# A change to a kernel

A Trainium2 kernel in raw Bass. Each change is traced through the code before it is run; then its result is given, and at the end why.

## The inputs

From the reference program:

~~~python
D_MODEL = 1024
BATCH = 1
SEQ = 512
DEPTH = 1
DEC_BATCH = 8
DEC_SEQ = 16
PAST_LEN = 512
CHUNK = 64
Q_BLOCK = 128
MIX_WIDTH = D_MODEL
SB_HEADS = 8
SB_HEAD_DIM = MIX_WIDTH // 2 // SB_HEADS
SB_WIDTH = SB_HEADS * SB_HEAD_DIM
MLA_HEADS = 8
MLA_NOPE_DIM = 64
MLA_ROPE_DIM = 32
MLA_V_DIM = (MIX_WIDTH - SB_WIDTH) // MLA_HEADS
MLA_WIDTH = MLA_HEADS * MLA_V_DIM
MLA_Q_RANK = 384
MLA_KV_RANK = 256
MLA_QK_DIM = MLA_NOPE_DIM + MLA_ROPE_DIM
MLA_SCALE = MLA_QK_DIM ** -0.5
ROPE_BASE = 10000.0
IN_SPLITS = (SB_WIDTH, 2 * SB_WIDTH, 3 * SB_WIDTH,
             3 * SB_WIDTH + MLA_Q_RANK, 3 * SB_WIDTH + MLA_Q_RANK + MLA_KV_RANK)
IN_WIDTH = 3 * SB_WIDTH + MLA_Q_RANK + MLA_KV_RANK + MLA_ROPE_DIM
PEER_HEADS = 8
PEER_N_KEYS = 128
PEER_N_EXPERTS = PEER_N_KEYS * PEER_N_KEYS
PEER_KEY_DIM = 256
PEER_HALF = PEER_KEY_DIM // 2
PEER_TOPK = 16
PEER_TOKEN_BLOCK = 256
ADA_SCALE = 0.5
NORM_EPS = 1e-6
kernel_name = 'sb_mla_peer_streaming_encoder_step'
def setup_inputs(seed: int = 0) -> dict:
    key = jax.random.key(seed)
    ks = iter(jax.random.split(key, 40))
    f32 = jnp.float32
    def nrm(shape, scale):
        return jax.random.normal(next(ks), shape, f32) * scale
    def gain(shape):
        return 1.0 + 0.02 * jax.random.normal(next(ks), shape, f32)
    L, D = DEPTH, D_MODEL
    return {
        'x_prompt': nrm((BATCH, SEQ, D), 1.0),
        'x_sample': nrm((DEC_BATCH, DEC_SEQ, D), 1.0),
        'c_prompt': nrm((BATCH, D), 1.0),
        'c_sample': nrm((DEC_BATCH, D), 1.0),
        'cache_sb_k': nrm((L, DEC_BATCH, PAST_LEN, SB_HEADS, SB_HEAD_DIM), 1.0),
        'cache_sb_v': nrm((L, DEC_BATCH, PAST_LEN, SB_HEADS, SB_HEAD_DIM), 1.0),
        'cache_mla_ckv': nrm((L, DEC_BATCH, PAST_LEN, MLA_KV_RANK), 1.0),
        'cache_mla_krope': nrm((L, DEC_BATCH, PAST_LEN, MLA_ROPE_DIM), 1.0),
        'w_ada': nrm((L, D, 6 * D), ADA_SCALE * D ** -0.5),
        'b_ada': nrm((L, 6 * D), 0.01),
        'g_mix_pre': gain((L, D)),
        'g_mix_post': gain((L, D)),
        'g_ffn_pre': gain((L, D)),
        'g_ffn_post': gain((L, D)),
        'w_in': nrm((L, D, IN_WIDTH), D ** -0.5),
        'g_q_lat': gain((L, MLA_Q_RANK)),
        'g_kv_lat': gain((L, MLA_KV_RANK)),
        'w_uq': nrm((L, MLA_Q_RANK, MLA_HEADS * MLA_QK_DIM), MLA_Q_RANK ** -0.5),
        'w_uk': nrm((L, MLA_KV_RANK, MLA_HEADS, MLA_NOPE_DIM), MLA_KV_RANK ** -0.5),
        'w_uv': nrm((L, MLA_KV_RANK, MLA_HEADS, MLA_V_DIM), MLA_KV_RANK ** -0.5),
        'g_sb_out': gain((L, SB_WIDTH)),
        'g_mla_out': gain((L, MLA_WIDTH)),
        'w_out': nrm((L, MIX_WIDTH, D), MIX_WIDTH ** -0.5),
        'w_peer_q': nrm((L, D, PEER_HEADS * PEER_KEY_DIM), D ** -0.5),
        'sub_keys_1': nrm((L, PEER_N_KEYS, PEER_HALF), PEER_HALF ** -0.5),
        'sub_keys_2': nrm((L, PEER_N_KEYS, PEER_HALF), PEER_HALF ** -0.5),
        'u_experts': nrm((L, PEER_N_EXPERTS, D), D ** -0.5),
        'v_experts': nrm((L, PEER_N_EXPERTS, D), 1.0),
    }
def setup_inputs(seed=0):
    import zlib
    import numpy as np
    out = dict(_drawn_inputs(seed))
    spreads = {}
    factors = {'g_ffn_post': 8.0, 'g_q_lat': 2.751}
    for name, (base, spread) in spreads.items():
        noise = np.random.default_rng([zlib.crc32(name.encode()), seed]).standard_normal(out[name].shape)
        drawn = base * np.exp(spread * noise) if base else spread * noise
        out[name] = jnp.asarray(drawn.astype(out[name].dtype))
    for name, factor in factors.items():
        out[name] = (out[name] * factor).astype(out[name].dtype)
    return out
~~~

## The kernel

This version passes the check below. Parts that the changes do not touch are left out, as marked.

~~~python
import itertools
import math
from contextlib import ExitStack
import numpy as np
import concourse.bass as bass
from concourse import mybir
F32 = mybir.dt.float32
U32 = mybir.dt.uint32
BF16 = mybir.dt.bfloat16
F32R = mybir.dt.float32r
ALU = mybir.AluOpType
ACT = mybir.ActivationFunctionType
AX_X = mybir.AxisListType.X
P = 128
D = 1024
KD = D // P
SEQ = 512
NSEQ = 8
STEP = 16
PAST = 512
KEYS = PAST + STEP
N = SEQ + NSEQ * STEP
NT = N // P
PT = SEQ // P
# ... lines 25 to 27 left out
DN = DT * P
CHUNK = 64
H = 8
HD = 64
SBW = H * HD
QR = 384
KVR = 256
ROPE = 32
RH = ROPE // 2
QK = HD + ROPE
LAT = QR + KVR + ROPE
INW = 3 * SBW + LAT
NKEYS = 128
TOPK = 16
NEXP = NKEYS * NKEYS
# ... lines 43 to 48 left out
WIDE = 96
# ... lines 50 to 71 left out
        at, n = CCOL[name]
# ... lines 73 to 92 left out
    def __init__(self, eng, sem, at=0):
        self.eng, self.sem, self.n = eng, sem, at
# ... lines 95 to 98 left out
    def wait(self, n=None):
# ... lines 100 to 107 left out
        mine = {}
# ... lines 109 to 116 left out
        PS = ctx.enter_context(nc.psum_tensor("PS", [P, 8, 512], F32))
        const = sb("const", 0, [P, NCONST])
        C = {k: const[:, a:a + n] for k, (a, n) in CCOL.items()}
        ident = C["ident"]
# ... lines 121 to 134 left out
def phase_condition_and_project(nc, A, env):
    sb, sem, PS, ident = (env[k] for k in ("sb", "sem", "PS", "ident"))
    const, vecT, adaT, coef, stat, cT, x, hT = (env[k] for k in ("const", "vecT", "adaT", "coef", "stat", "cT", "x", "hT"))
    GROUPS = [(SBW, SBW), (2 * SBW, SBW), (3 * SBW, LAT // 2), (3 * SBW + LAT // 2, LAT // 2), (0, SBW)]
    NG = len(GROUPS)
# ... lines 140 to 152 left out
    qT = sb("qT", 26, [P, SBW // P, N])
    kT = sb("kT", 36, [P, SBW // P, N])
# ... lines 155 to 167 left out
    q_psum, q_ready = sem("q_psum"), sem("q_ready")
# ... lines 169 to 242 left out
            def keys(t):
                act.wait_ge(tok_psum[0], t + 1)
                if t >= 2:
                    act.wait_ge(sbk_out[t % 2], 16 * (t // 2))
                    act.wait_ge(kT_psum, t - 1)
                act.activation(ktok[t % 2][:], PS[:, t % 2, :], ACT.Copy).then_inc(tok_ready[0], 1)
# ... lines 249 to 306 left out
            def turn(t):
                pe.wait_ge(xn_ready, t + 1)
                for b in range(2):
                    if t >= 2:
                        pe.wait_ge(hT_ready, 2 * (t - 2) + b + 1)
                    for j in range(4):
                        k = 4 * b + j
                        mm = pe.transpose(PS[:, 4 + 2 * (t % 2) + b, j * P:(j + 1) * P], xn[t % 2][:, k * P:(k + 1) * P], ident)
                    mm.then_inc(xT_psum, 1)
# ... lines 316 to 431 left out
        dst = out[:, cols, t * P:(t + 1) * P]
        src = psum.rearrange("p (k n) -> p k n", k=4)
        s, h = (v[:, cols, 0:1].broadcast_to((P, 4, P)) for v in (scale, shift))
    else:
        dst = out[:, cols, t * P:(t + 1) * P].rearrange("p k (s q) -> p k s q", q=STEP)
        src = psum.rearrange("p (k s q) -> p k s q", k=4, q=STEP)
# ... lines 438 to 442 left out
    sb, sem, PS, C, ident = (env[k] for k in ("sb", "sem", "PS", "C", "ident"))
    vecT, stat, lat, junk, qT = (env[k] for k in ("vecT", "stat", "lat", "junk", "qT"))
    CQ, CK = QR // P, KVR // P
    wuq = sb("wuq", 135, [P, CQ, H * QK])
    wuk = sb("wuk", 144, [P, CK, H * HD])
    wuv = sb("wuv", 148, [P, CK, H * HD])
# ... lines 449 to 451 left out
    ckvT = sb("ckvT", 74, [P, CK, N])
    qmT = sb("qmT", 79, [QK, H, N])
    kmT = sb("kmT", 99, [QK, H, SEQ])
    vm = sb("vm", 115, [P, PT, SBW])
    krT = sb("krT", 123, [QK, P])
# ... lines 457 to 460 left out
    qabsT = sb("qabsT", 18, [P, CK, H, P])
# ... lines 462 to 564 left out
            def queries(t):
                pe.wait_ge(rot_ready, t + 1)
                for b in range(2):
                    if t:
                        pe.wait_ge(qm_ready[b], t)
                    for j in range(4):
                        h = 4 * b + j
                        mm = pe.transpose(PS[0:QK, 4 + b, j * P:(j + 1) * P], qtok[t % 2][:, h * QK:(h + 1) * QK], ident)
                    mm.then_inc(qm_psum, 1)
# ... lines 574 to 660 left out
def phase_prompt_attention(nc, A, env):
    sb, sem, PS, C, ident = (env[k] for k in ("sb", "sem", "PS", "C", "ident"))
    stat, qT, kT, vt, qmT, kmT, vm = (env[k] for k in ("stat", "qT", "kT", "vt", "qmT", "kmT", "vm"))
    osT = sb("osT", 135, [P, SBW // P, N])
    omT = sb("omT", 145, [P, SBW // P, N])
    KBLK = PAST // P
    cache = {"kc": [sb("kc0", 46, [P, KBLK, SBW]), sb("kc1", 99, [P, KBLK, SBW])],
             "vc": [sb("vc0", 54, [P, KBLK, SBW]), sb("vc1", 107, [P, KBLK, SBW])],
             "cc": [sb("cc0", 62, [P, KBLK, KVR]), sb("cc1", 115, [P, KBLK, KVR])],
             "kr": [sb("kr0", 201, [P, KBLK, QK]), sb("kr1", 119, [P, KBLK, QK])],
             "vnew": [sb("vnew0", 155, [P, SBW]), sb("vnew1", 131.5, [P, SBW])],
             "cnew": [sb("cnew0", 157, [P, KVR]), sb("cnew1", 133.5, [P, KVR])]}
    cache.update({n: [nc.alloc_semaphore(f"{n}{i}") for i in range(2)] for n in ("kc_in", "vc_in", "cc_in", "kr_in", "new_in")})
    wuv, wuv_in = sb("wuv_again", 203, [P, KVR // P, SBW]), nc.alloc_semaphore("wuv_again_in")
    zeroed = sem("pa_zeroed")
    env["env"].update(osT=osT, omT=omT, cache=cache, wuv_again=wuv, wuv_again_in=wuv_in)
    t1 = sb("t1", 189, [P, 2, SEQ])
    t2 = sb("t2", 193, [P, 2, SEQ])
    pr = sb("pr", 197, [P, 2, SEQ])
    aT = sb("aT", 10, [P, 2, PT, P])
    pT = sb("pT", 14, [P, 2, PT, P])
# ... lines 682 to 689 left out
    S = {n: sem("pa_" + n) for n in names}
    ROUNDS = [(i, hp) for i in range(PT) for hp in range(H // 2)]
    R = len(ROUNDS)
# ... lines 693 to 695 left out
    with nc.Block() as block:
# ... lines 697 to 714 left out
        def _(act):
            def softplus(r):
# ... lines 717 to 727 left out
            def softmax(r):
                w = W(r)
                act.wait_ge(S["s_bias"], r + 1)
                if r:
                    act.wait_ge(S["mT_psum"], r)
                for j in range(2):
                    act.activation(pr[:, j, 0:w], PS[:, 2 + j, 0:w], ACT.Exp, bias=peak[:, j:j + 1], scale=MLA_SCALE,
                                   accum_out=total[:, j:j + 1]).then_inc(S["p_exp"], 1)
# ... lines 736 to 758 left out
        def _(pe):
            def sb_scores(r):
# ... lines 761 to 763 left out
                for j in range(2):
                    own = slice(j * HD, (j + 1) * HD)
# ... lines 766 to 786 left out
            def values(r, v, wT, need, free, bank, done):
# ... lines 788 to 821 left out
        def _(dve):
# ... lines 823 to 827 left out
                dve.tensor_reduce(peak, PS[:, 2:4, 0:w], AX_X, ALU.max).then_inc(S["s_peak"], 1)
                dve.wait_ge(S["s_peak"], r + 1)
                dve.tensor_scalar(peak, peak, -MLA_SCALE, None, ALU.mult).then_inc(S["s_bias"], 1)
# ... lines 831 to 836 left out
            def weights(r):
# ... lines 838 to 843 left out
                    dve.tensor_scalar(pr[:, j, 0:w], pr[:, j, 0:w], inverse[:, j:j + 1], None, ALU.mult).then_inc(S["p_ready"], 1)
# ... lines 845 to 851 left out
                dve.tensor_copy(osT[:, hp, i * P:(i + 1) * P], PS[:, 6, 0:P]).then_inc(S["os_out"], 1)
            weights(0)
            for r, (i, hp) in enumerate(ROUNDS):
# ... lines 855 to 857 left out
                last = w - 1
                for j in range(2):
                    n = 2 * r + j
                    rev = (lambda b: b[:, j, last::-1])
                    dve.wait_ge(S["soft"], n + 1)
                    dve.tensor_tensor_scan(rev(t2), C["ones"][:, 0:1].broadcast_to((P, w)), rev(t1), 0.0, ALU.mult, ALU.add).then_inc(S["tail"], 1)
                    dve.wait_ge(S["tail"], n + 1)
                    dve.tensor_tensor(t2[:, j, 0:w], PS[:, j, 0:w], t2[:, j, 0:w], ALU.subtract).then_inc(S["logit"], 1)
                transposed(r, pT, "mT_psum", "mT1", "om_psum")
                if r:
                    attended(r - 1)
                if r + 1 < R:
                    weights(r + 1)
                transposed(r, aT, "aT_psum", "aT1", "os_psum")
            attended(R - 1)
            dve.wait_ge(S["ada_psum"], 2 * R)
            dve.tensor_tensor(adaT[:, 2 * KD:NM, :], rest.rearrange("p (m c) -> p m c", c=NC_),
                              vecT[:, 2 * KD:NM].unsqueeze(2).broadcast_to((P, NREST, NC_)), ALU.add).then_inc(S["ada_ready"], 1)
            dve.wait_ge(S["ada_ready"], 1)
            dve.tensor_scalar(coef[:, 1], adaT[:, SC2:SC2 + KD, :], 1.0, None, ALU.add).then_inc(S["coef_step"], 1)
            dve.wait_ge(S["coef_step"], 1)
            g = VROW["g_ffn_pre"]
            dve.tensor_tensor(coef[:, 1], coef[:, 1], vecT[:, g:g + KD].unsqueeze(2).broadcast_to((P, KD, NC_)), ALU.mult
                              ).then_inc(S["coef_step"], 1)
def load_sample(sp, A, cache, b, e, part):
    if part == "keys":
        sp.dma_start(cache["kc"][e][:], A["cache_sb_k"][0, b].rearrange("(k p) h d -> p k (h d)", p=P)).then_inc(cache["kc_in"][e], 16)
        sp.dma_start(cache["kr"][e][:, :, HD:QK], A["cache_mla_krope"][0, b].rearrange("(k p) c -> p k c", p=P)).then_inc(cache["kr_in"][e], 16)
    elif part == "latents":
        sp.dma_start(cache["cc"][e][:], A["cache_mla_ckv"][0, b].rearrange("(k p) c -> p k c", p=P)).then_inc(cache["cc_in"][e], 16)
        sp.dma_start(cache["cnew"][e][0:STEP, :], A["ckv_s"][0, b]).then_inc(cache["new_in"][e], 16)
    else:
        sp.dma_start(cache["vc"][e][:], A["cache_sb_v"][0, b].rearrange("(k p) h d -> p k (h d)", p=P)).then_inc(cache["vc_in"][e], 16)
        sp.dma_start(cache["vnew"][e][0:STEP, :], A["sbv_s"][0, b].rearrange("q h d -> q (h d)")).then_inc(cache["new_in"][e], 16)
def phase_sample_attention(nc, A, env):
# ... lines 893 to 901 stand in the diff
    latT = sb("latT", 66, [P, CK, PAST])
    rotT = sb("rotT", 70, [QK, PAST])
    OWNERS = P // CQ
    qblk = sb("qblk", 72, [P, CQ, OWNERS])
    knew = sb("knew", 72.5, [P, CQ, STEP])
    ov = sb("ov", 134.5, [P, P])
    qabs = sb("qabs", 120.5, [P, CK, P])
    qrot = sb("qrot", 121.5, [QK, P])
    olatT = sb("olatT", 123.5, [P, CK, H, P])
    t1, t2, pr = sb("st1", 189, [P, KEYS]), sb("st2", 191.25, [P, KEYS]), sb("spr", 193.5, [P, KEYS])
# ... lines 912 to 1175 stand in the diff
    CW = SBW // P
    wout = sb("wout", 155, [P, KD, D])
    wq = [sb(f"wq{k}", 66 + 8 * k, [P, NQ * P]) for k in range(KD)]
    y = [sb(f"y{i}", 187 + 4 * i, [P, D]) for i in range(2)]
    gated = sb("gated", 130, [P, 2, KD, NC_])
    skey_raw = sb("skey_raw", 133, [P, 2, P])
    per_query = sb("per_query", 46, [P, 2, KD, P])
    xn = [sb(f"xm{i}", 195 + 4 * i, [P, D]) for i in range(2)]
    sq = sb("sq", 187, [P, 2 * CW, N])
    junk = sb("mjunk", 203, [P, D])[:]
    gmix, gffn = sb("gmix", 10, [P, 2, D]), sb("gffn", 18, [P, 2, D])
    env["env"].update(gffn=gffn, wq=wq, skey_raw=skey_raw)
    names = ("squared scaled ss_psum g_var g_sqrt g_rstd oa_psum ob_psum ya_ready y_ready y_sq y_var y_sqrt y_rstd "
             "gated row_psum row_ready mixed x1_ready x_sq x_var x_sqrt x_rstd xn_ready xT_psum h_ready step").split()
    S = {n: sem("mg_" + n) for n in names}
    wout_in = [sem(f"mg_wout_in{k}") for k in range(2)]
    wq_in = nc.alloc_semaphore("wq_in")
    sk_in, q_psum = nc.alloc_semaphore("sub_keys_in"), nc.alloc_semaphore("peer_q_psum")
# ... lines 1194 to 1196 left out
    groups = ((osT, "g_sb_out"), (omT, "g_mla_out"))
    with nc.Block() as block:
# ... lines 1199 to 1213 left out
        def _(act):
            for g, (o, _) in enumerate(groups):
# ... lines 1216 to 1245 left out
        def _(pe):
            pe.wait_ge(S["gated"], 4)
            for i in range(4):
                if i >= 2:
                    pe.wait_ge(S["row_ready"], i - 1)
                for k in range(KD):
                    per_token = gated[:, i // 2, k, 0:1].broadcast_to((P, P)) if i % 2 == 0 else per_query[:, i // 2, k, :]
                    bank = (6 if i % 2 == 0 else 4) + k // 4
# ... lines 1254 to 1277 left out
            def turn(t):
                pe.wait_ge(S["xn_ready"], t + 1)
                if t == 0:
                    pe.wait_ge(S["row_ready"], 4)
                for b in range(2):
                    if t >= 2:
                        pe.wait_ge(S["h_ready"], 2 * (t - 2) + b + 1)
                    for j in range(4):
                        k = 4 * b + j
                        mm = pe.transpose(PS[:, 4 + 2 * (t % 2) + b, j * P:(j + 1) * P], xn[t % 2][:, k * P:(k + 1) * P], ident)
                    mm.then_inc(S["xT_psum"], 1)
# ... lines 1289 to 1351 left out
def phase_keys(nc, A, env):
    sb, sem, PS, C, ident = (env[k] for k in ("sb", "sem", "PS", "C", "ident"))
# ... lines 1354 to 1357 left out
    SHORT = TOPK // 2
# ... lines 1359 to 1376 left out
    place, work = sb("place", 148, [P, H * TOPK]), sb("work", 148.5, [P, 2, H * TOPK])
# ... lines 1378 to 1387 left out
    parity = [sb(f"parity{i}", at, [P, 2, H * TOPK]) for i, at in enumerate((159, 181))]
# ... lines 1389 to 1401 left out
    S = {n: sem("pk_" + n) for n in names}
# ... lines 1403 to 1445 left out
            def queries(t, g):
                act.wait_ge(S["q_psum"], t * (NQ // 4) + g + 1)
                if t >= 2:
                    act.wait_ge(S["s_psum"], 4 * (t - 1))
                act.activation(qp[t % 2][:, 4 * g:4 * g + 4, :], PS[:, g % 2, :].rearrange("p (m n) -> p m n", m=4), ACT.Copy
                               ).then_inc(S["q_ready"], 1)
# ... lines 1452 to 1683 left out
PARTS = 4
# ... lines 1685 to 1688 left out
QUAD = 4
# ... lines 1690 to 1693 left out
    flat = A["gates"].rearrange("b p c n -> (b p c n)")[0:NEXP * DN]
# ... lines 1695 to 1710 left out
def phase_gates(nc, A, env):
    sb, sem, PS, C, sel = (env[k] for k in ("sb", "sem", "PS", "C", "sel"))
# ... lines 1713 to 1719 left out
    rows = [sb(f"rows{i}", at, [P, D]) for i, at in enumerate((62, 203, 10, 177, 181, 185, 189, 193, 197))]
    v_in = [nc.alloc_semaphore(f"v_in{i}") for i in range(2)]
    row_in = [nc.alloc_semaphore(f"row_in{i}") for i in range(len(rows))]
# ... lines 1723 to 1729 left out
    S = {n: sem("gt_" + n) for n in "marked hot_ready weighed hot_used table_ready early".split()}
# ... lines 1731 to 1737 left out
    def loop(eng, body, edge=None):
# ... lines 1739 to 1796 left out
            def body(n, g, e, at, token, last):
                pe.wait_ge(S["hot_ready"], n + 1)
                pe.wait_ge(S["weighed"], n + 1)
                pe.wait_ge(S["table_ready"], n + 1)
                for j in range(G):
                    mm = pe.matmul(PS[:, g, j * NKEYS:(j + 1) * NKEYS], second[g][:, j, :], first[g][:, j, :], start=True, stop=True)
                mm.then_inc(S["hot_used"], 1)
# ... lines 1804 to 1816 left out
            def body(n, g, e, at, token, last):
                if not last:
                    weigh(n + 1, (g + 1) % G, token + G)
                act.wait_ge(S["hot_used"], n + G + 1)
                act.activation(stage[e][:, :, bass.ds(at, G)], PS[:, g, :].rearrange("p (n i) -> p i n", n=G),
                               ACT.Copy).then_inc(S["table_ready"], 1)
            weigh(0, 0, 0)
            loop(act, body, edge)
def phase_experts(nc, A, env):
    sb, sem, PS, ident = (env[k] for k in ("sb", "sem", "PS", "ident"))
    x, h, u, gffn, stat, ahead = (env[k] for k in ("x", "h", "u", "gffn", "stat", "ahead"))
    eidx, egate, htok, vraw, rows, v_in, row_in, steps = (env[k] for k in ("eidx", "egate", "htok", "vraw", "rows", "v_in", "row_in", "steps"))
    NCH = NEXP // P
# ... lines 1830 to 1841 left out
    R = len(rows)
# ... lines 1843 to 1848 left out
    S = {n: sem("ex_" + n) for n in names}
# ... lines 1850 to 1854 left out
    PER = len(steps) // NCH
# ... lines 1856 to 2002 left out
            def turn(i, q, b, first, first_of_all=False):
                if b == 0 and q % PAIR == 0 and not (first and q < QUAD):
                    pe.wait_ge(u_in[q // PAIR % UP], i * 16 + (16 * (q // QUAD) - 16 * QA))
                if not first_of_all:
                    pe.wait_ge(S["uT_lo"], i * (2 * QUAD) + (2 * q + b - 2 * KA))
                for j in range(4):
                    k = 4 * b + j
                    mm = pe.transpose(PS[:, 0, j * P:(j + 1) * P], u[q // PAIR % UP][:, q % PAIR, k * P:(k + 1) * P], ident)
                mm.then_inc(S["uT_psum"], 1)
# ... lines 2012 to 2131 left out
def declare(nc, arrays):
# ... lines 2133 to 2138 left out
    dram["gates"] = nc.dram_tensor("gates", (N // TB, NKEYS, NKEYS, TB), F32).ap()
# ... lines 2140 to 2150 left out
~~~

## The check

Each version is built for the chip and then run in the instruction-level simulator with its race detector on. The run must end, and the outputs must be finite and agree with the reference within bounds. A version can fail by a data race, a semaphore race, a deadlock, NaN or inf, wrong values, a read of memory that it has not written, or a refusal by the build. The simulator fills memory that was never written with NaN and refuses most reads of bytes that still belong to an earlier tile. The race detector takes semaphore waits and drains, with what follows from them, as order. Queue order serves between TensorE's matmuls and transposes, except in the row-tile case below; on another engine it does not order a compute instruction's write after an earlier compute instruction's read, whatever the distance. It also counts as data races, when nothing orders them, two engines on one PSUM bank and 32-partition quadrant, reads included; two matmuls from different row tiles of one tiling mode into one bank and quadrant; and two Pool instructions in which different Q7 cores both read or both write the same 16 partitions, the cores being counted from each operand's start partition. A wait on an engine's compute instruction covers its earlier compute instructions. Most reads of SBUF or PSUM bytes last written under another tensor's name are refused, padding included.

## Change 1, to the kernel above

~~~diff
--- before.py
+++ after.py
@@ -893,9 +893,18 @@
     sb, sem, PS, C, ident = (env[k] for k in ("sb", "sem", "PS", "C", "ident"))
     stat, qT, kT, qmT, ckvT, krT, qabsT, osT, omT = (env[k] for k in ("stat", "qT", "kT", "qmT", "ckvT", "krT", "qabsT", "osT", "omT"))
     KBLK, CQ, CK = PAST // P, SBW // P, KVR // P
+    LAST = NSEQ - 1
     flat = PS[:].rearrange("p b n -> p (b n)")
-    z, s = flat[:, 0:KEYS], flat[:, 1024:1024 + KEYS]
-    s_new = flat[:, 1024 + PAST:1024 + PAST + WIDE]
+    B0, B1, B2, B3 = 2, 3, 4, 5
+    z, z_new = flat[:, 0:KEYS], slice(PAST, PAST + WIDE)
+    s, s_past, s_new = flat[:, 6 * 512:6 * 512 + KEYS], flat[:, 6 * 512:7 * 512], flat[:, 7 * 512:7 * 512 + WIDE]
+    def p_new(j):
+        return PS[0:STEP, 7 if j == LAST else 1, P:2 * P]
+    def a_new(last):
+        return PS[0:STEP, 1 if last else 7, P:2 * P]
+    def ov_bank(last):
+        return B2 if last else 0
+    ol_ps = 2 * P
     cache = env["cache"]
     kc, vc, cc, kr, vnew, cnew = (cache[k] for k in ("kc", "vc", "cc", "kr", "vnew", "cnew"))
     keyT = sb("keyT", 10, [P, CQ, PAST])
@@ -912,264 +921,318 @@
     aT, pT = sb("saT", 196, [P, KBLK + 1, P]), sb("spT", 198.5, [P, KBLK + 1, P])
     wuv, wuv_in = env["wuv_again"], env["wuv_again_in"]
     peak, total, inverse = stat[:, 3, 0:1], stat[:, 4, 0:1], stat[:, 5, 0:1]
-    names = ("zeroed qblk_ready q_ready z_psum s_psum z_abs soft1 soft2 soft tail logit a_ready s_peak s_bias "
-             "p_exp p_inv p_ready turned turn0 turn1 ol_psum ol_out ov_psum ov_out os_psum os_out om_psum om_out").split()
+    names = ("blk_zero cache_zero own_zero qblk_ready q_ready z_psum s_psum z_abs soft1 soft2 soft tail logit a_ready s_peak s_bias "
+             "p_exp p_inv p_ready key_turned lat_turned p_turned a_turned out0 out1 out2 out3 pn_out an_out "
+             "ol_psum ol_out ov_psum ov_out os_psum os_out om_psum om_out").split()
     S = {n: sem("sa_" + n) for n in names}
     IN = cache
-    turn = [S["turn0"], S["turn1"]]
-    KV, OWN = CQ + CK + 1, 4
-    PER = OWN + KV
-    def new_cols(b, step=STEP):
-        return bass.ds(SEQ + b * step, step)
+    def at(j, per, more):
+        return per * j + more if isinstance(j, int) else j[0] * (2 * per) + (per * (1 + j[1]) + more)
+    def new_cols(j, more=0, base=SEQ):
+        return bass.ds(at(j, STEP, more * STEP + base), STEP)
+    def side(j):
+        return j % 2 if isinstance(j, int) else 1 - j[1]
+    def loaded(j, more, per=16):
+        if isinstance(j, int):
+            return per * ((j + more) // 2 + 1)
+        return j[0] * per + per * ((1 + j[1] + more) // 2 + 1)
     def owners(c):
         return slice(c * OWNERS, (c + 1) * OWNERS)
     def wide(cols):
         return cols.unsqueeze(1).broadcast_to((cols.shape[0], WIDE // STEP, STEP))
-    def loop(eng, body):
+    def periods(eng, body):
+        body(0)
         with eng.Fori(0, NSEQ // 2 - 1) as pair:
-            body(pair, 0, True, True)
-            body(pair, 1, True, True)
-        body(NSEQ // 2 - 1, 0, True, False)
-        body(NSEQ // 2 - 1, 1, False, False)
-    def place(e, n, caches):
-        return 2 * KV + (PER if caches else OWN) * e + n
-    def piece(pair, e, n, caches):
-        return pair * (2 * PER) + place(e, n, caches)
-    def parity(e, n, caches):
-        return place(e, n, caches) % 2
-    def before(pair, e, n, caches):
-        return pair * PER + (place(e, n, caches) // 2 + 1)
-    def weight_target(n, e):
-        bank, dst = 4 + e, (pT, aT)[n // 2]
-        if n % 2 == 0:
-            return dst[:, 0:KBLK, :], PS[:, bank, :].rearrange("p (k n) -> p k n", n=P)
-        return dst[0:STEP, KBLK, :], PS[0:STEP, bank, 0:P]
-    def cache_target(n, e):
-        bank = 4 + e
-        if n < CQ:
-            return keyT[:, n, :], PS[:, bank, :]
-        if n < CQ + CK:
-            return latT[:, n - CQ, :], PS[:, bank, :]
-        return rotT[:], PS[0:QK, bank, :]
-    def evacuate_first(eng, copy, mine, i):
-        for n in range(KV):
-            if (i * KV + n) % 2 == mine:
-                eng.wait_ge(S["turned"], i * KV + n + 1)
-                copy(*cache_target(n, mine)).then_inc(turn[mine], 1)
-    def evacuate(eng, copy, mine, pair, e, ns, caches):
-        for n in ns:
-            if parity(e, n, caches) == mine:
-                eng.wait_ge(S["turned"], piece(pair, e, n, caches) + 1)
-                copy(*(weight_target(n, mine) if n < OWN else cache_target(n - OWN, mine))).then_inc(turn[mine], 1)
+            body((pair, 0))
+            body((pair, 1))
+        body(LAST)
+    def blocks(rows, bank):
+        return [PS[0:rows, bank, k * P:(k + 1) * P] for k in range(KBLK)]
     with nc.Block() as block:
         @block.sync
         def _(sp):
-            sp.wait_ge(S["zeroed"], 3)
+            def values(j):
+                sp.wait_ge(S["ov_psum"], at(j, 1, 0))
+                load_sample(sp, A, cache, at(j, 1, 1), 1 - side(j), "values")
+            def keys(j):
+                sp.wait_ge(S["lat_turned"], at(j, 3, 6))
+                load_sample(sp, A, cache, at(j, 1, 3), 1 - side(j), "keys")
+            def latents(j):
+                sp.wait_ge(S["ol_psum"], at(j, 1, 1))
+                load_sample(sp, A, cache, at(j, 1, 2), side(j), "latents")
+            sp.wait_ge(S["cache_zero"], 3)
             for part in ("keys", "latents", "values"):
                 load_sample(sp, A, cache, 1, 1, part)
-            with sp.Fori(1, NSEQ // 2) as it:
-                for e in range(2):
-                    sp.wait_ge(S["turned"], it * (2 * PER) + ((e - 2) * PER + KV))
-                    load_sample(sp, A, cache, it * 2 + e, e, "keys")
-                    sp.wait_ge(S["ol_psum"], it * 2 + (e - 1))
-                    load_sample(sp, A, cache, it * 2 + e, e, "latents")
-                    sp.wait_ge(S["ov_psum"], it * 2 + (e - 1))
-                    load_sample(sp, A, cache, it * 2 + e, e, "values")
+            sp.wait_ge(S["lat_turned"], 3)
+            load_sample(sp, A, cache, 2, 0, "keys")
+            keys(0)
+            latents(0)
+            with sp.Fori(0, NSEQ // 2 - 2) as pair:
+                for j in ((pair, 0), (pair, 1)):
+                    values(j)
+                    keys(j)
+                    latents(j)
+            values(LAST - 2)
+            latents(LAST - 2)
+            values(LAST - 1)
         @block.gpsimd
         def _(pool):
-            pool.memset(vnew[1][:], 0.0).then_inc(S["zeroed"], 1)
-            pool.memset(cnew[1][:], 0.0).then_inc(S["zeroed"], 1)
-            pool.memset(kr[1][:, :, 0:HD], 0.0).then_inc(S["zeroed"], 1)
-            pool.memset(qblk[:], 0.0).then_inc(S["zeroed"], 1)
-            pool.memset(aT[:, KBLK, :], 0.0).then_inc(S["zeroed"], 1)
-            pool.memset(pT[:, KBLK, :], 0.0).then_inc(S["zeroed"], 1)
+            pool.memset(qblk[:], 0.0).then_inc(S["blk_zero"], 1)
+            pool.memset(kr[1][:, :, 0:HD], 0.0).then_inc(S["cache_zero"], 1)
+            pool.memset(cnew[1][:], 0.0).then_inc(S["cache_zero"], 1)
+            pool.memset(vnew[1][:], 0.0).then_inc(S["cache_zero"], 1)
+            pool.memset(pT[:, KBLK, :], 0.0).then_inc(S["own_zero"], 1)
+            pool.memset(aT[:, KBLK, :], 0.0).then_inc(S["own_zero"], 1)
         @block.scalar
         def _(act):
             def copy(dst, src):
                 return act.activation(dst, src, ACT.Copy)
             act.preload_act_table_set("natural_log_exp_and_others")
-            act.sem_inc(turn[0], 1)
-            act.sem_inc(S["ol_out"], 1)
-            act.wait_ge(S["zeroed"], 6)
-            evacuate_first(act, copy, 0, 0)
-            def softplus(b):
-                act.wait_ge(S["z_psum"], b + 1)
+            def key_piece(j, more, n, out):
+                act.wait_ge(S["key_turned"], at(j, CQ, more * CQ + n + 1))
+                copy(keyT[:, n, :], PS[:, B0 + n, :]).then_inc(S[out], 1)
+            def first_latents(j, more):
+                act.wait_ge(S["lat_turned"], at(j, 3, more * 3 + 1))
+                copy(latT[:, 0, :], PS[:, B1, :]).then_inc(S["out1"], 1)
+            def rotary(j, more):
+                act.wait_ge(S["lat_turned"], at(j, 3, more * 3 + 3))
+                copy(rotT[:], PS[0:QK, B3, :]).then_inc(S["out3"], 1)
+            def latent_sums(j):
+                act.wait_ge(S["ol_psum"], at(j, 1, 1))
+                act.activation(olatT[:, :, :, new_cols(j, base=0)],
+                               PS[:, 7, ol_ps:ol_ps + CK * P].rearrange("p (c h q) -> p c h q", c=CK, h=H), ACT.Copy).then_inc(S["ol_out"], 1)
+            def body(j):
+                act.wait_ge(S["z_psum"], at(j, 1, 1))
                 act.activation(t1[:], z, ACT.Abs).then_inc(S["z_abs"], 1)
-                act.wait_ge(S["z_abs"], b + 1)
+                act.wait_ge(S["z_abs"], at(j, 1, 1))
                 act.activation(t1[:], t1[:], ACT.Exp, scale=-1.0).then_inc(S["soft1"], 1)
-                act.wait_ge(S["soft1"], b + 1)
+                act.wait_ge(S["soft1"], at(j, 1, 1))
                 act.activation(t1[:], t1[:], ACT.Ln, bias=1.0).then_inc(S["soft2"], 1)
-            def softmax(b):
-                act.wait_ge(S["s_bias"], b + 1)
+                act.wait_ge(S["logit"], at(j, 1, 1))
+                act.activation(t2[:], t2[:], ACT.Exp).then_inc(S["a_ready"], 1)
+                act.wait_ge(S["s_bias"], at(j, 1, 1))
                 act.activation(pr[:], s, ACT.Exp, bias=peak, scale=MLA_SCALE, accum_out=total).then_inc(S["p_exp"], 1)
-            def stick(b):
-                act.wait_ge(S["logit"], b + 1)
-                act.activation(t2[:], t2[:], ACT.Exp).then_inc(S["a_ready"], 1)
-            def body(pair, e, more, caches):
-                b = pair * 2 + e
-                evacuate(act, copy, 0, pair, e, (0, 1), caches)
-                act.wait_ge(S["ol_psum"], b + 1)
-                act.activation(olatT[:, :, :, bass.ds(b * STEP, STEP)],
-                               PS[:, 7, 0:CK * P].rearrange("p (c h q) -> p c h q", c=CK, h=H), ACT.Copy).then_inc(S["ol_out"], 1)
-                if more:
-                    softplus(b + 1)
-                evacuate(act, copy, 0, pair, e, (2, 3), caches)
-                if more:
-                    softmax(b + 1)
-                act.wait_ge(S["ov_psum"], b + 1)
-                copy(ov[:], PS[:, 6, 0:P]).then_inc(S["ov_out"], 1)
-                if caches:
-                    evacuate(act, copy, 0, pair, e, range(OWN, OWN + KV - 3), caches)
-                if more:
-                    stick(b + 1)
-                if caches:
-                    evacuate(act, copy, 0, pair, e, range(OWN + KV - 3, PER), caches)
-            softplus(0)
-            softmax(0)
-            stick(0)
-            evacuate_first(act, copy, 0, 1)
-            loop(act, body)
+                if j != 0:
+                    act.wait_ge(S["ov_psum"], at(j, 1, 0))
+                    copy(ov[:], PS[:, ov_bank(False), 0:P]).then_inc(S["ov_out"], 1)
+                if j != LAST:
+                    key_piece(j, 1, 1, "out1")
+                    key_piece(j, 1, 3, "out3")
+                else:
+                    act.wait_ge(S["a_turned"], NSEQ)
+                    copy(aT[0:STEP, KBLK, :], a_new(True)).then_inc(S["an_out"], 1)
+                act.wait_ge(S["p_turned"], at(j, 1, 1))
+                if j == 0:
+                    act.wait_ge(S["own_zero"], 1)
+                copy(pT[:, 0:KBLK, :], PS[:, B0, :].rearrange("p (k n) -> p k n", n=P)).then_inc(S["out0"], 1)
+                if j != LAST:
+                    first_latents(j, 1)
+                    rotary(j, 1)
+                else:
+                    act.wait_ge(S["ov_psum"], NSEQ)
+                    copy(ov[:], PS[:, ov_bank(True), 0:P]).then_inc(S["ov_out"], 1)
+                latent_sums(j)
+            key_piece(0, 0, 1, "out1")
+            key_piece(0, 0, 3, "out3")
+            first_latents(0, 0)
+            rotary(0, 0)
+            periods(act, body)
         @block.tensor
         def _(pe):
-            def turn_piece(out, ins, bank, before):
-                pe.wait_ge(turn[bank], before)
-                for k, (o, i, idn) in enumerate(zip(out, ins, [ident] * len(ins))):
-                    mm = pe.transpose(o, i, idn)
-                mm.then_inc(S["turned"], 1)
-            def cache_pieces(e, count, ns, bank_of, before):
+            def turn(outs, ins):
+                for o, i in zip(outs, ins):
+                    mm = pe.transpose(o, i, ident)
+                return mm
+            def key_pieces(j, more, ns):
+                e = (side(j) + more) % 2
+                pe.wait_ge(IN["kc_in"][e], loaded(j, more))
                 for n in ns:
-                    bank = bank_of(n)
-                    if n < CQ:
-                        src, arrived, rows, width = kc[e], "kc_in", P, slice(n * P, (n + 1) * P)
-                    elif n < CQ + CK:
-                        src, arrived, rows, width = cc[e], "cc_in", P, slice((n - CQ) * P, (n - CQ + 1) * P)
-                    else:
-                        src, arrived, rows, width = kr[e], "kr_in", QK, slice(0, QK)
-                    pe.wait_ge(IN[arrived][e], count)
-                    turn_piece([PS[0:rows, 4 + bank, k * P:(k + 1) * P] for k in range(KBLK)],
-                               [src[:, k, width] for k in range(KBLK)], bank, before(n))
-            cache_pieces(0, 16, range(KV), lambda n: n % 2, lambda n: n // 2 + 1)
-            pe.wait_ge(turn[0], (KV + 1) // 2 + 1)
-            pe.wait_ge(turn[1], KV // 2 + 1)
-            def scores(b):
-                pe.wait_ge(S["qblk_ready"], b + 1)
+                    if more:
+                        pe.wait_ge(S[f"out{n}"], at(j, 2 + (n == 0), 2 - (n == 0)))
+                    turn(blocks(P, B0 + n), [kc[e][:, k, n * P:(n + 1) * P] for k in range(KBLK)]).then_inc(S["key_turned"], 1)
+            def latent_pieces(j, more):
+                e = (side(j) + more) % 2
+                pe.wait_ge(IN["cc_in"][e], loaded(j, more))
+                for n in range(CK):
+                    pe.wait_ge(S[f"out{1 + n}"], at(j, 2, 2 * more + 1))
+                    turn(blocks(P, B1 + n), [cc[e][:, k, n * P:(n + 1) * P] for k in range(KBLK)]).then_inc(S["lat_turned"], 1)
+                pe.wait_ge(IN["kr_in"][e], loaded(j, more))
+                pe.wait_ge(S["out3"], at(j, 2, 2 * more + 1))
+                turn(blocks(QK, B3), [kr[e][:, k, :] for k in range(KBLK)]).then_inc(S["lat_turned"], 1)
+            def key_scores(j):
+                pe.wait_ge(S["qblk_ready"], at(j, 1, 1))
+                if j != 0:
+                    pe.wait_ge(S["logit"], at(j, 1, 0))
+                    if j != 1:
+                        pe.wait_ge(S["os_out"], at(j, 1, -1))
                 for c in range(CQ):
                     pe.matmul(flat[owners(c), 0:PAST], qblk[:, c, :], keyT[:, c, :], start=True, stop=True)
                 for c in range(CQ):
-                    pe.matmul(flat[owners(c), PAST:PAST + WIDE], qblk[:, c, :], wide(knew[:, c, :]), start=True, stop=False)
-                mm = pe.matmul(flat[:, PAST:PAST + WIDE], ident, wide(C["new_drop"]), start=False, stop=True)
-                mm.then_inc(S["z_psum"], 1)
-                pe.wait_ge(S["q_ready"], (b + 1) * 2)
+                    pe.matmul(flat[owners(c), z_new], qblk[:, c, :], wide(knew[:, c, :]), start=True, stop=False)
+                pe.matmul(flat[:, z_new], ident, wide(C["new_drop"]), start=False, stop=True).then_inc(S["z_psum"], 1)
+            def latent_scores(j):
+                pe.wait_ge(S["q_ready"], at(j, 2, 2))
+                if j != 0:
+                    pe.wait_ge(S["an_out"], at(j, 1, 0))
+                for n in range(1, 4):
+                    pe.wait_ge(S[f"out{n}"], at(j, 2, 2))
                 for c in range(CK):
-                    pe.matmul(s[:, 0:PAST], qabs[:, c, :], latT[:, c, :], start=c == 0, stop=False)
-                pe.matmul(s[:, 0:PAST], qrot[:], rotT[:], start=False, stop=True)
+                    pe.matmul(s_past, qabs[:, c, :], latT[:, c, :], start=c == 0, stop=False)
+                pe.matmul(s_past, qrot[:], rotT[:], start=False, stop=True)
                 for c in range(CK):
-                    pe.matmul(s_new, qabs[:, c, :], wide(ckvT[:, c, new_cols(b)]), start=c == 0, stop=False)
-                pe.matmul(s_new, qrot[:], wide(krT[:, bass.ds(b * STEP, STEP)]), start=False, stop=True).then_inc(S["s_psum"], 1)
-            scores(0)
-            cache_pieces(1, 16, range(KV), lambda n: (KV + n) % 2, lambda n: (KV + n) // 2 + 1)
-            def body(pair, e, more, caches):
-                b = pair * 2 + e
-                for w, (src, need) in enumerate(((pr, "p_ready"), (t2, "a_ready"))):
-                    if w and more:
-                        pe.wait_ge(S["logit"], b + 1)
-                        scores(b + 1)
-                    pe.wait_ge(S[need], b + 1)
-                    n = 2 * w
-                    bank = parity(e, n, caches)
-                    turn_piece([PS[:, 4 + bank, k * P:(k + 1) * P] for k in range(KBLK)],
-                               [src[:, k * P:(k + 1) * P] for k in range(KBLK)], bank, before(pair, e, n, caches))
-                    turn_piece([PS[0:STEP, 5 - bank, 0:P]], [src[:, PAST:KEYS]], 1 - bank, before(pair, e, n + 1, caches))
-                    pe.wait_ge(turn[bank], before(pair, e, n, caches) + 1)
-                    pe.wait_ge(turn[1 - bank], before(pair, e, n + 1, caches) + 1)
-                    if w == 0:
-                        pe.wait_ge(IN["new_in"][e], pair * 32 + 32)
-                        pe.wait_ge(S["ol_out"], b + 1)
-                        for c in range(CK):
-                            for k in range(KBLK + 1):
-                                v = cc[e][:, k, c * P:(c + 1) * P] if k < KBLK else cnew[e][:, c * P:(c + 1) * P]
-                                mm = pe.matmul(PS[:, 7, c * P:(c + 1) * P], v, pT[:, k, :], start=k == 0, stop=k == KBLK)
-                        mm.then_inc(S["ol_psum"], 1)
-                    else:
-                        pe.wait_ge(IN["vc_in"][e], pair * 16 + 16)
-                        pe.wait_ge(S["os_out"], b + 1)
-                        def pieces(ns):
-                            if caches:
-                                cache_pieces(e, pair * 16 + 32, ns, lambda n: parity(e, OWN + n, caches),
-                                             lambda n: before(pair, e, OWN + n, caches))
-                        for k in range(KBLK + 1):
-                            for c in range(CQ):
-                                v = vc[e][:, k, c * P:(c + 1) * P] if k < KBLK else vnew[e][:, c * P:(c + 1) * P]
-                                mm = pe.matmul(PS[owners(c), 6, 0:P], aT[:, k, owners(c)], v, start=k == 0, stop=k == KBLK)
-                        mm.then_inc(S["ov_psum"], 1)
-                        pieces((0, 1))
-                        pe.wait_ge(S["ov_out"], b + 1)
-                        pe.transpose(PS[:, 6, P:2 * P], ov[:], ident).then_inc(S["os_psum"], 1)
-                        pieces((2, 3, 4, 5, 6))
-            loop(pe, body)
-            pe.wait_ge(S["ol_out"], NSEQ + 1)
+                    pe.matmul(s_new, qabs[:, c, :], wide(ckvT[:, c, new_cols(j)]), start=c == 0, stop=False)
+                pe.matmul(s_new, qrot[:], wide(krT[:, new_cols(j, base=0)]), start=False, stop=True).then_inc(S["s_psum"], 1)
+            def turn_sticks(j, more, bank):
+                pe.wait_ge(S["a_ready"], at(j, 1, more + 1))
+                if more:
+                    pe.wait_ge(S["ol_out"], at(j, 1, 0))
+                turn([a_new(not more)], [t2[:, PAST:KEYS]])
+                turn(blocks(P, bank), [t2[:, k * P:(k + 1) * P] for k in range(KBLK)]).then_inc(S["a_turned"], 1)
+            def stick_values(j, more):
+                e = (side(j) + more) % 2
+                if more:
+                    pe.wait_ge(S["logit"], at(j, 1, 1))
+                else:
+                    pe.wait_ge(S["out1"], 2 * NSEQ + 1)
+                    pe.wait_ge(S["an_out"], NSEQ)
+                pe.wait_ge(IN["vc_in"][e], loaded(j, more))
+                pe.wait_ge(IN["new_in"][e], loaded(j, more, 32))
+                for k in range(KBLK + 1):
+                    for c in range(CQ):
+                        v = vc[e][:, k, c * P:(c + 1) * P] if k < KBLK else vnew[e][:, c * P:(c + 1) * P]
+                        mm = pe.matmul(PS[owners(c), ov_bank(not more), 0:P], aT[:, k, owners(c)], v, start=k == 0, stop=k == KBLK)
+                mm.then_inc(S["ov_psum"], 1)
+            def turn_values(j, more):
+                pe.wait_ge(S["ov_out"], at(j, 1, more + 1))
+                pe.transpose(PS[:, ov_bank(not more), P:2 * P], ov[:], ident).then_inc(S["os_psum"], 1)
+            def turn_probabilities(j):
+                pe.wait_ge(S["p_ready"], at(j, 1, 1))
+                pe.wait_ge(S["out0"], at(j, 3, 2 - (j == LAST)))
+                turn([p_new(j)], [pr[:, PAST:KEYS]])
+                turn(blocks(P, B0), [pr[:, k * P:(k + 1) * P] for k in range(KBLK)]).then_inc(S["p_turned"], 1)
+            def latent_values(j):
+                e = side(j)
+                pe.wait_ge(S["out0"], at(j, 3, 3 - (j == LAST)))
+                pe.wait_ge(S["pn_out"], at(j, 1, 1))
+                pe.wait_ge(IN["new_in"][e], loaded(j, 0, 32))
+                if j != 0:
+                    pe.wait_ge(S["ol_out"], at(j, 1, 0))
+                for c in range(CK):
+                    for k in range(KBLK + 1):
+                        v = cc[e][:, k, c * P:(c + 1) * P] if k < KBLK else cnew[e][:, c * P:(c + 1) * P]
+                        mm = pe.matmul(PS[:, 7, ol_ps + c * P:ol_ps + (c + 1) * P], v, pT[:, k, :], start=k == 0, stop=k == KBLK)
+                mm.then_inc(S["ol_psum"], 1)
+            def body(j):
+                key_scores(j)
+                if j != 0:
+                    turn_sticks(j, -1, B0)
+                latent_scores(j)
+                if j != 0:
+                    pe.wait_ge(S["out0"], at(j, 3, 1))
+                if j != LAST:
+                    key_pieces(j, 1, (0,))
+                if j != 0:
+                    stick_values(j, -1)
+                if j != LAST:
+                    key_pieces(j, 1, (1, 2, 3))
+                else:
+                    turn_sticks(j, 0, B1)
+                if j != 0:
+                    turn_values(j, -1)
+                if j == LAST:
+                    stick_values(j, 0)
+                turn_probabilities(j)
+                if j != LAST:
+                    latent_pieces(j, 1)
+                else:
+                    turn_values(j, 0)
+                latent_values(j)
+            key_pieces(0, 0, range(CQ))
+            latent_pieces(0, 0)
+            periods(pe, body)
+            pe.wait_ge(S["ol_out"], NSEQ)
             pe.wait_ge(wuv_in, 16)
             for h in range(H):
                 rows = slice((h % 2) * HD, (h % 2 + 1) * HD)
                 for c in range(CK):
-                    mm = pe.matmul(PS[rows, 4, h // 2 * P:(h // 2 + 1) * P], wuv[:, c, h * HD:(h + 1) * HD], olatT[:, c, h, :],
+                    mm = pe.matmul(PS[rows, B3, h // 2 * P:(h // 2 + 1) * P], wuv[:, c, h * HD:(h + 1) * HD], olatT[:, c, h, :],
                                    start=c == 0, stop=c == CK - 1)
             mm.then_inc(S["om_psum"], 1)
         @block.vector
         def _(dve):
             def copy(dst, src):
                 return dve.tensor_copy(dst, src)
-            def queries(b):
-                dve.tensor_copy(knew[:], kT[:, :, new_cols(b)])
-                for j in range(2):
-                    rows = slice(j * HD, (j + 1) * HD)
-                    ins = dve.tensor_copy(qblk[rows, :, j * STEP:(j + 1) * STEP], qT[rows, :, new_cols(b)])
-                    if j:
-                        ins.then_inc(S["qblk_ready"], 1)
-                dve.tensor_copy(qabs[:].rearrange("p c (h q) -> p c h q", q=STEP), qabsT[:, :, :, bass.ds(b * STEP, STEP)]).then_inc(S["q_ready"], 1)
-                dve.tensor_copy(qrot[:].rearrange("p (h q) -> p h q", q=STEP), qmT[:, :, new_cols(b)]).then_inc(S["q_ready"], 1)
-            dve.sem_inc(turn[1], 1)
-            dve.sem_inc(S["os_out"], 1)
-            dve.wait_ge(S["zeroed"], 6)
-            queries(0)
-            evacuate_first(dve, copy, 1, 0)
-            def weights(b, weights_turned):
-                dve.wait_ge(S["s_psum"], b + 1)
+            def key_queries(j, more):
+                copy(knew[:], kT[:, :, new_cols(j, more)])
+                for i in range(2):
+                    rows = slice(i * HD, (i + 1) * HD)
+                    ins = copy(qblk[rows, :, i * STEP:(i + 1) * STEP], qT[rows, :, new_cols(j, more)])
+                ins.then_inc(S["qblk_ready"], 1)
+            def latent_queries(j, more):
+                copy(qabs[:].rearrange("p c (h q) -> p c h q", q=STEP), qabsT[:, :, :, new_cols(j, more, 0)]).then_inc(S["q_ready"], 1)
+                copy(qrot[:].rearrange("p (h q) -> p h q", q=STEP), qmT[:, :, new_cols(j, more)]).then_inc(S["q_ready"], 1)
+            def key_piece(j, more, n, out):
+                dve.wait_ge(S["key_turned"], at(j, CQ, more * CQ + n + 1))
+                copy(keyT[:, n, :], PS[:, B0 + n, :]).then_inc(S[out], 1)
+            def second_latents(j, more):
+                dve.wait_ge(S["lat_turned"], at(j, 3, more * 3 + 2))
+                copy(latT[:, 1, :], PS[:, B2, :]).then_inc(S["out2"], 1)
+            def sticks(j, more, bank, out):
+                dve.wait_ge(S["a_turned"], at(j, 1, more + 1))
+                copy(aT[:, 0:KBLK, :], PS[:, bank, :].rearrange("p (k n) -> p k n", n=P)).then_inc(S[out], 1)
+            def values(j, more):
+                dve.wait_ge(S["os_psum"], at(j, 1, more + 1))
+                for i in range(2):
+                    rows = slice(i * HD, (i + 1) * HD)
+                    own = PS[rows, ov_bank(not more), P:2 * P].rearrange("p (c j q) -> p c j q", c=CQ, j=2)[:, :, i, :]
+                    ins = copy(osT[rows, :, new_cols(j, more)], own)
+                ins.then_inc(S["os_out"], 1)
+            def body(j):
+                dve.wait_ge(S["z_psum"], at(j, 1, 1))
+                if j != LAST:
+                    key_queries(j, 1)
+                if j != 0:
+                    sticks(j, -1, B0, "out0")
+                    copy(aT[0:STEP, KBLK, :], a_new(False)).then_inc(S["an_out"], 1)
+                dve.wait_ge(S["soft2"], at(j, 1, 1))
+                dve.scalar_tensor_tensor(out=t1[:], in0=z, scalar=0.0, in1=t1[:], op0=ALU.max, op1=ALU.add).then_inc(S["soft"], 1)
+                dve.wait_ge(S["soft"], at(j, 1, 1))
+                dve.tensor_tensor_scan(t2[:, ::-1], C["ones"][:, 0:1].broadcast_to((P, KEYS)), t1[:, ::-1], 0.0, ALU.mult, ALU.add).then_inc(S["tail"], 1)
+                dve.wait_ge(S["tail"], at(j, 1, 1))
+                dve.tensor_tensor(t2[:], z, t2[:], ALU.subtract).then_inc(S["logit"], 1)
+                dve.wait_ge(S["s_psum"], at(j, 1, 1))
                 dve.tensor_reduce(peak, s, AX_X, ALU.max).then_inc(S["s_peak"], 1)
-                dve.wait_ge(S["s_peak"], b + 1)
+                dve.wait_ge(S["s_peak"], at(j, 1, 1))
                 dve.tensor_scalar(peak, peak, -MLA_SCALE, None, ALU.mult).then_inc(S["s_bias"], 1)
-                dve.wait_ge(S["soft2"], b + 1)
-                dve.scalar_tensor_tensor(out=t1[:], in0=z, scalar=0.0, in1=t1[:], op0=ALU.max, op1=ALU.add).then_inc(S["soft"], 1)
-                dve.wait_ge(S["p_exp"], b + 1)
+                if j != LAST:
+                    key_piece(j, 1, 0, "out0")
+                else:
+                    sticks(j, 0, B1, "out1")
+                dve.wait_ge(S["p_exp"], at(j, 1, 1))
                 dve.reciprocal(inverse, total).then_inc(S["p_inv"], 1)
-                dve.wait_ge(S["p_inv"], b + 1)
+                dve.wait_ge(S["p_inv"], at(j, 1, 1))
                 dve.tensor_scalar(pr[:], pr[:], inverse, None, ALU.mult).then_inc(S["p_ready"], 1)
-                dve.wait_ge(S["soft"], b + 1)
-                if weights_turned is not None:
-                    dve.wait_ge(S["turned"], weights_turned)
-                dve.tensor_tensor_scan(t2[:, ::-1], C["ones"][:, 0:1].broadcast_to((P, KEYS)), t1[:, ::-1], 0.0, ALU.mult, ALU.add).then_inc(S["tail"], 1)
-                dve.wait_ge(S["tail"], b + 1)
-                dve.tensor_tensor(t2[:], z, t2[:], ALU.subtract).then_inc(S["logit"], 1)
-            weights(0, None)
-            evacuate_first(dve, copy, 1, 1)
-            queries(1)
-            def body(pair, e, more, caches):
-                b = pair * 2 + e
-                evacuate(dve, copy, 1, pair, e, range(OWN), caches)
-                if more:
-                    weights(b + 1, pair * (2 * PER) + (2 * KV + (PER if caches else OWN) * e + OWN))
-                if caches:
-                    evacuate(dve, copy, 1, pair, e, range(OWN, PER), caches)
-                    queries(b + 2)
-                dve.wait_ge(S["os_psum"], b + 1)
-                for j in range(2):
-                    rows = slice(j * HD, (j + 1) * HD)
-                    own = PS[rows, 6, P:2 * P].rearrange("p (c j q) -> p c j q", c=CQ, j=2)[:, :, j, :]
-                    ins = dve.tensor_copy(osT[rows, :, new_cols(b)], own)
-                ins.then_inc(S["os_out"], 1)
-            loop(dve, body)
+                if j != LAST:
+                    key_piece(j, 1, 2, "out2")
+                if j != 0:
+                    values(j, -1)
+                dve.wait_ge(S["p_turned"], at(j, 1, 1))
+                copy(pT[0:STEP, KBLK, :], p_new(j)).then_inc(S["pn_out"], 1)
+                if j != LAST:
+                    second_latents(j, 1)
+                    latent_queries(j, 1)
+                else:
+                    values(j, 0)
+            dve.wait_ge(S["blk_zero"], 1)
+            key_queries(0, 0)
+            key_piece(0, 0, 0, "out0")
+            key_piece(0, 0, 2, "out2")
+            latent_queries(0, 0)
+            second_latents(0, 0)
+            dve.wait_ge(S["own_zero"], 2)
+            periods(dve, body)
             dve.wait_ge(S["om_psum"], 1)
-            dve.tensor_copy(omT[:, :, SEQ:N], PS[:, 4, :].rearrange("p (c n) -> p c n", c=CQ)).then_inc(S["om_out"], 1)
+            copy(omT[:, :, SEQ:N], PS[:, B3, :].rearrange("p (c n) -> p c n", c=CQ)).then_inc(S["om_out"], 1)
 def phase_merge(nc, A, env):
     sb, sem, PS, C, ident = (env[k] for k in ("sb", "sem", "PS", "C", "ident"))
     vecT, adaT, coef, stat, x, hT, osT, omT = (env[k] for k in ("vecT", "adaT", "coef", "stat", "x", "hT", "osT", "omT"))
~~~

### Trace

1. The hunks, in order.
 - Banks: `z` stays in banks 0 and 1. `s` moves to banks 6 and 7, and `s_new` to bank 7 columns 0:96. `p_new` is bank 1 (bank 7 at the last trip) and `a_new` is bank 7 (bank 1 at the last), both columns 128:256. `ov` uses bank 0 (bank 4 at the last), and the latent sums use bank 7 columns 256:512.
 - Names: `zeroed`, `turned`, `turn0` and `turn1` go. Three zero semaphores, four turned, four `out` and `pn_out`, `an_out` arrive.
 - Helpers: `at`, `side`, `loaded`, `new_cols`, `periods`.
 - SP, Pool, ACT, PE and DVE bodies are rewritten, with stick values delayed by one sample. The final `om` goes to bank 5.

2. Do the indices agree? `periods` runs 0, then pairs 0..2, then 7. For `(pair, i)`, j = 2·pair+1+i. `at` gives 2·per·pair + per·(1+i) + more = per·j + more. `side` gives 1 for i=0 and 0 for i=1. `loaded((pair,0),-1)` is 16·pair+16, right for sample 2·pair. `loaded(7,-1)` is 64, the fourth load on side 0. The tests `j != 0` and `j != LAST` are true for tuples, and `2 - (j == LAST)` is 2. Indices hold.

3. SP. Keys: 1 and 2 explicitly, 3 by `keys(0)`, 4..7 by j=1..4. Latents: 1, then 2, 3..6, and 7 by `latents(5)`. Values: 1, then 2..5, 6, 7. Each is loaded once.
 - Overwrite: `keys(j)` waits `lat_turned` 3j+6, which is all pieces of sample j+1, the side's previous owner of `kc` and `kr`. `latents(j)` waits `ol_psum` j+1, the last use of `cc` and `cnew`. `values(j)` waits `ov_psum` j, so sample j-1's values are finished. Closed.
 - Can `new_in` be met by the wrong DMA? Sample 2's latents can raise side 0 above 32 only after `ol_psum` 1, and `latent_values(0)` had waited for 32 first. Sample 4's follow the wait for 64. The later wait in `stick_values(j,-1)` is already satisfied by the same full count. This matters because the Trainium skill's DMA page warns about two DMAs sharing a semaphore; here every first wait needs both full increments.

4. Zeroes. SP waits `cache_zero` 3 before filling side 1, so PE sees those bytes through the DMA counts. DVE waits `blk_zero` before `qblk`, and `own_zero` 2 before the periods. ACT's last write of `aT[0:STEP, KBLK]` follows DVE and PE through `a_turned`. Nothing unwritten is reached.

5. `out` counts. Initially `out0` is 1. In trip j, `sticks` makes it 3j+1, key piece 0 makes 3j+2, and ACT's `pT` copy makes 3j+3. Trip 0 skips sticks: 2, 3. Trip 4 gives 13, 14, 15. Trip 7 gives 22, 23. `turn_probabilities` asks 2, 14, 22 and `latent_values` 3, 15, 23. Two engines increment it, but each handover passes through PE's wait and next `turned`, so no increment substitutes for another. `out1..3` stand at 2j+2 when sample j is ready. At the last trip DVE makes `out1` 17, exactly the count requested.

6. Does `key_scores(0)` read `keyT[:,0,:]` without waiting on `out0`? `latent_pieces(0,0)` waits `out2` 1, raised on DVE after key piece 0, and a wait covers earlier instructions. Pieces 1 and 3 are covered by `out1` and `out3`. For later j, the preceding trip waits `out0` 3(j-1)+2 and `out1..3` 2j+1. Closed. `keyT` and `latT` writers wait on PE transposes issued after the scores that read them.

7. Banks 0 and 1. `key_scores(j)` waits `logit` j and `os_out` j-1, so old `z` and the turned values of sample j-2 are read. `latent_values(j-1)` already waited `pn_out` j for bank 1. `stick_values(j,-1)` waits `logit` j+1 before overwriting bank 0. ACT's Abs precedes `soft2`, hence logit. `ov_out` separates ACT's read from PE's transpose, and `os_psum` separates that from DVE. `turn_probabilities` waits `p_ready`, later than logit on DVE even at j=0. No bank overlap.

8. Bank 7 is the most crowded. `turn_sticks(j,-1)` waits `ol_out` j. DVE reads `a_new` and raises `an_out` to j, then `latent_scores` waits for j. DVE's peak precedes ACT's exp through `s_bias`. PE writes the latent sums only after `p_ready`, which follows `p_exp`. ACT's evacuation ends before the next turn. In trip 7 `p_new` also lies there: DVE's `pn_out` 8 precedes `latent_values`. The PSUM page of the Trainium skill makes a start clear bits over the whole bank on the quadrants written, so open groups were checked: `s_new` ends before `p_new` or `ol`, and each `ol` column group closes before the next starts. The stick groups interleave only across different quadrants. Sums survive.

9. Banks 2 to 5. Sticks leave bank 2 at `out0` 3j+1, before key piece 0. Piece 0 leaves before probabilities, and `pT` leaves before `latent_values`, ahead of the next sticks. Banks 3..5 wait 2j+2 for keys and 2j+3 for latents. Last trip: sticks use bank 3 and `ov` bank 4, both freed by the waits at 16 in `latent_scores(7)`. Bank 5 was freed by `out3` 16 before the final matmuls.

10. SBUF reuse. DVE's scan overwrites `t2` after `a_turned` j; for j=0 no older reader exists. ACT's `t1` write follows the preceding logit. `pr` is rewritten after ACT's wait on `p_turned`. `inverse` is written after DVE's wait on `p_turned`, whose PE wait covered `p_ready`, so that same-engine overwrite is ordered. `qblk` and `knew` follow `z_psum`; `qabs` and `qrot` follow `s_psum`. For `aT`, DVE and ACT wait on a transpose issued after the old values matmuls; `ov` likewise follows `ov_psum`.

11. Can it lock? Trip 4: PE scores, turns sample 3's sticks (`a_ready` 4), and DVE frees banks 2 and 7. PE then makes latent scores and key piece 0, waits `logit` 5, and does values. ACT reaches `ov_psum` 4 after its exp; DVE reaches `p_ready` before key piece 2. Neither needs probabilities first. Trip 7: `a_turned` 8 releases DVE's `out1` 17 and ACT's `an_out` 8, then `ov_psum` 8, `p_turned` 8, `ov_out` 8, `ol_psum` 8. ACT reads `p_turned` before `ov_psum` 8, and PE issues both before `turn_values(7,0)`. SP's loads each wait on an earlier trip. No cycle.

12. Build. Shapes match: `[16,128]` transposes from `[128,16]`, `[128,4,128]` copies, `s` 3072:3600. Pool touches only SBUF. The phase goes from 28 to 37 names; `sem`'s release is left out, so the total cannot be formed.

13. The forecast is a pass. The riskiest access is PE's write of `s_new` over bank 7 beside DVE's read of `a_new`, and it is closed by `pe.wait_ge(S["an_out"], at(j, 1, 0))`. Remaining doubt lies in the hidden semaphore helper and any small ordering missed.

Verdict before the run: it passes the check (chance of passing: 86 in 100).

### Result

The version passed the check.

## Why change 1 passed

A near version failed with a data race:

~~~text
PsumBankConflict: PSUM bank conflict (core 0): PE WRITE(PS) and the earlier Activation READ(PS) both use PSUM bank 7, partitions 0-31, and nothing orders them: the earlier instruction is Activation instruction #317 and engine PE is only synchronized with Activation instructions through #316.
Prior Instruction I-4156 : ACT Activation wait:S[sa_ol_psum]>=1 out=[dt.float32@olatT_3990_set:[[2048, 128], [128, 16], [1, 16]]] in=[dt.float32@PS_set+3840:[[4096, 128], [1, 256]], 0, 1, 0] func=ActivationFunctionType.Copy  update:S[sa_ol_out]++1
[cut]
~~~

From that version to this one (the hunks that bear on the fault; 15 others are left out):

~~~diff
--- before.py
+++ after.py
@@ -899,6 +899,11 @@
     z, z_new = flat[:, 0:KEYS], slice(PAST, PAST + WIDE)
     s, s_past, s_new = flat[:, 6 * 512:6 * 512 + KEYS], flat[:, 6 * 512:7 * 512], flat[:, 7 * 512:7 * 512 + WIDE]
-    p_new, a_new, os_ps = PS[0:STEP, 1, P:2 * P], PS[0:STEP, 1, 2 * P:3 * P], slice(3 * P, 4 * P)
-    ov_ps, ol_ps = slice(P, 2 * P), 2 * P
+    def p_new(j):
+        return PS[0:STEP, 7 if j == LAST else 1, P:2 * P]
+    def a_new(last):
+        return PS[0:STEP, 1 if last else 7, P:2 * P]
+    def ov_bank(last):
+        return B2 if last else 0
+    ol_ps = 2 * P
     cache = env["cache"]
     kc, vc, cc, kr, vnew, cnew = (cache[k] for k in ("kc", "vc", "cc", "kr", "vnew", "cnew"))
@@ -1076,10 +1085,15 @@
             def turn_sticks(j, more, bank):
                 pe.wait_ge(S["a_ready"], at(j, 1, more + 1))
-                turn([a_new], [t2[:, PAST:KEYS]])
+                if more:
+                    pe.wait_ge(S["ol_out"], at(j, 1, 0))
+                turn([a_new(not more)], [t2[:, PAST:KEYS]])
                 turn(blocks(P, bank), [t2[:, k * P:(k + 1) * P] for k in range(KBLK)]).then_inc(S["a_turned"], 1)
-            def stick_values(j, more, out, count):
+            def stick_values(j, more):
                 e = (side(j) + more) % 2
-                pe.wait_ge(S[out], count)
-                pe.wait_ge(S["an_out"], at(j, 1, more + 1))
+                if more:
+                    pe.wait_ge(S["logit"], at(j, 1, 1))
+                else:
+                    pe.wait_ge(S["out1"], 2 * NSEQ + 1)
+                    pe.wait_ge(S["an_out"], NSEQ)
                 pe.wait_ge(IN["vc_in"][e], loaded(j, more))
                 pe.wait_ge(IN["new_in"][e], loaded(j, more, 32))
~~~

The tightest spot is PSUM bank 7. It holds `s_new`, the latent sums read by `latent_sums`, and now also `a_new(False)` and, in the last trip, `p_new(LAST)`. In `turn_sticks` the lines `if more:` and `pe.wait_ge(S["ol_out"], at(j, 1, 0))` make PE wait for ACT's evacuation of sample j-1 before its first write of the trip to that bank. `latent_scores(j)` comes later on PE, so the wait covers `s_new` too. `an_out` covers DVE's read of `a_new(False)`.

The near version had no such wait there. Its I-4156 reads `PS_set+3840`, which is 7 × 512 + 256, waits `sa_ol_psum` >= 1 and raises `sa_ol_out`: the `latent_sums` of trip 0. PE was synchronized only through #316, likely `rotary(0, 1)`, whose `out3` count of 4 PE awaits in `latent_scores(1)`. The PE instruction is not named; it is likely the first `s_new` matmul of trip 1. The old `turn_sticks` wrote `a_new` in bank 1, and its next `ol_out` wait was likely the one in `latent_values`, whose lines are not printed for that version.

The deciding rule is the checker's: two engines on one bank and 32-partition quadrant need an order. The message applies it, and the Trainium skill's PSUM page calls such a collision a hardware error on trn2.

The trace in hindsight. The forecast was right. Step 8 decided it: it places the latent sums in bank 7 and has `turn_sticks(j,-1)` wait `ol_out` j, the order whose absence stopped the near version. The closing step names another pair in that bank, DVE's read of `a_new`, closed by `an_out`; that order is needed too. The `out0` requests 2, 14, 22 and 3, 15, 23, `out1` at 17, and the 28 and 37 names recount correctly. Step 12 rested on the left-out `sem` helper; the pass settles that the semaphores suffice in this build. It also settles step 11's question of a lock for the simulated run. Behaviour on a chip: not run.

To carry over. When a software-pipelined rewrite packs several short-lived results into one PSUM bank, list every reader of that bank by engine and find, for the first TensorE write of the next trip, a wait that covers each reader's last read, even where the columns are disjoint.
